# A change to a kernel

A Trainium2 kernel in raw Bass. Each change is traced through the code before it is run; then its result is given, and at the end why.

## The inputs

From the reference program:

~~~python
D_MODEL = 1024
BATCH = 1
SEQ = 512
DEPTH = 2
HEAD_DIM = 64
MLA_HEADS = 8
MLA_NOPE = 64
MLA_ROPE = 32
MLA_V = 64
MLA_Q_LORA = 384
MLA_KV_LORA = 256
ROPE_THETA = 10000.0
SWA_HEADS = 8
SWA_KV_HEADS = 2
SWA_WINDOW = 128
REL_BUCKETS = 32
REL_MAX_DIST = 128
FOX_HEADS = 16
D_FF = 4 * D_MODEL
D_PLE = 256
BLOCK_Q = 128
DN_ALPHA = (2 * DEPTH) ** 0.25
DN_BETA = (8 * DEPTH) ** -0.25
NORM_EPS = 1e-5
NEG_INF = -1e30
N_EVEN = (DEPTH + 1) // 2
N_ODD = DEPTH // 2
EVEN_SPLIT = (MLA_Q_LORA, MLA_KV_LORA, MLA_ROPE, SWA_HEADS * HEAD_DIM,
              SWA_KV_HEADS * HEAD_DIM, SWA_KV_HEADS * HEAD_DIM)
EVEN_IN = MLA_Q_LORA + MLA_KV_LORA + MLA_ROPE + (SWA_HEADS + 2 * SWA_KV_HEADS) * HEAD_DIM
EVEN_MIX = MLA_HEADS * MLA_V + SWA_HEADS * HEAD_DIM
ODD_SPLIT = (FOX_HEADS * HEAD_DIM, FOX_HEADS * HEAD_DIM, FOX_HEADS * HEAD_DIM, FOX_HEADS)
ODD_IN = 3 * FOX_HEADS * HEAD_DIM + FOX_HEADS
ODD_MIX = FOX_HEADS * HEAD_DIM
DEPTH_2 = 1
GLA_HEADS = 4
GLA_DK = 64
def setup_inputs(seed=0):
    out = dict(first_inputs(seed))
    for name, value in second_inputs(seed + 1).items():
        if name != "x":
            out[name + "_2"] = value
    return out
def setup_inputs(seed=0):
    import zlib
    import numpy as np
    out = dict(_drawn_inputs(seed))
    spreads = {}
    factors = {'ev_q_norm': 8.0,
     'ev_kv_norm': 8.0,
     'ev_sinks': 32.602,
     'ple_b_gate': 7.487,
     'b_gate_2': 8.0,
     'gla_norm_g_2': 7.882,
     'norm2_g_2': 4.797,
     'norm_f_g_2': 22.575,
     'rel_bias': 3.003}
    for name, (base, spread) in spreads.items():
        noise = np.random.default_rng([zlib.crc32(name.encode()), seed]).standard_normal(out[name].shape)
        drawn = base * np.exp(spread * noise) if base else spread * noise
        out[name] = __import__('jax').numpy.asarray(drawn.astype(out[name].dtype))
    for name, factor in factors.items():
        out[name] = (out[name] * factor).astype(out[name].dtype)
    return out
~~~

## The kernel

This version passes the check below. Parts that the changes do not touch are left out, as marked.

~~~python
from contextlib import ExitStack
import numpy as np
import concourse.bass as bass
from concourse import mybir
F32 = mybir.dt.float32
F32R = mybir.dt.float32r
ALU = mybir.AluOpType
ACT = mybir.ActivationFunctionType
P = 128
S = 512
T = S // P
D = 1024
KD = D // P
UNIT = 512
CHUNK = 2 * UNIT
RAW = 4
WS = 2
# ... lines 18 to 21 left out
HD = 64
MLA_H, SWA_H, FOX_H = 8, 8, 16
ROPE = 32
MLA_SCALE = (HD + ROPE) ** -0.5
Q_LORA, KV_LORA = 384, 256
# ... lines 27 to 38 left out
FIRST, CHUNKS = {}, 0
for _name, _n in STAGES:
    FIRST[_name] = CHUNKS
# ... lines 42 to 52 left out
E_FIRST = 6
E_FOX = 12
FOX0 = 16
# ... lines 56 to 78 left out
class Order:
    def __init__(self, engine, sem):
        self.engine, self.sem, self.n, self.extra = engine, sem, 0, 0
# ... lines 82 to 85 left out
    def mark(self, instruction):
        self.n += 1
        instruction.then_inc(self.sem, 1)
# ... lines 89 to 104 left out
def program(nc, d, out):
    ctx = ExitStack()
    with ctx:
        def sb(name, shape, dt=F32, at=ctx):
            return at.enter_context(nc.sbuf_tensor(name, shape, dt))
        def sem(name):
            return ctx.enter_context(nc.semaphore(name))
        X = sb("X", [P, T, D])
        XTH = sb("XTH", [P, KD, S], F32R)
        XTL = sb("XTL", [P, KD, S], F32R)
        RW = sb("RW", [P, RAW, CHUNK])
        WH = sb("WH", [P, WS, CHUNK], F32R)
        WL = sb("WL", [P, WS, CHUNK], F32R)
# ... lines 118 to 125 left out
        GAINS = sb("GAINS", [P, 7, KD])
# ... lines 127 to 130 left out
        RSTD = sb("RSTD", [P, T])
        MN = sb("MN", [P, 4, T])
        SM = sb("SM", [P, 4, T])
        ES = sb("ES", [P, 4, T])
        NB = sb("NB", [P, 4, T])
        PS = ctx.enter_context(nc.psum_tensor("PS", [P, 8, S], F32))
# ... lines 137 to 147 stand in the diff
        prepare.close()
        gates = ExitStack()
        STEPS = sb("STEPS", [P, 7 * P], at=gates)
        SWR = sb("SWR", [P, KD, RANK], at=gates)
        SWH = sb("SWH", [P, KD, P], F32R, at=gates)
# ... lines 153 to 158 left out
        gates.close()
        attend = ExitStack()
# ... lines 161 to 168 left out
        first = ExitStack()
        PB1 = sb("PB1", [P, 3, 1280], at=first)
        QM = sb("QM", [P, MLA_H, S], at=first)
        KMH = sb("KMH", [P, MLA_H, S], F32R, at=first)
        VM = sb("VM", [P, T, 512], at=first)
# ... lines 174 to 270 left out
        chunk_used = sem("chunk_used")
# ... lines 272 to 286 left out
        evac = sem("evacuated")
# ... lines 288 to 290 left out
        lat_turned = sem("latent_turned")
        lat_hi = sem("latent_hi")
        lat_lo = sem("latent_lo")
        k_rotated = sem("k_rotated")
        k_turned_hi = sem("k_rotated_hi")
# ... lines 296 to 301 stand in the diff
        vstaged = sem("values_staged")
        scored = sem("scored")
        masked = sem("masked")
        sunk = sem("sinks_exp")
        biased = sem("exp_biases")
# ... lines 307 to 399 left out
        def _(pool):
            own = Order(pool, pool_own)
            def cut(i, j):
                pool.wait_ge(landed[j % RAW], 16 * (j // RAW + 1) + 16 * i)
                if j >= WS:
                    pool.wait_ge(chunk_used, j - WS + 1 + RAW * i)
                pool.sem_inc(hi_split, 1)
                pool.tensor_scalar(WH[:, j % WS, :], RW[:, j % RAW, :], 1.0, 1.0,
                                   ALU.mult, ALU.mult).then_inc(hi_split, 1)
                pool.wait_ge(hi_split, 2 * (j + 1) + 2 * RAW * i)
                pool.tensor_tensor(WL[:, j % WS, :], RW[:, j % RAW, :], WH[:, j % WS, :].bitcast(F32),
                                   ALU.subtract).then_inc(lo_split, 1)
            def stage(hi, lo, src, done):
                own(pool.tensor_scalar(hi, src, 1.0, 1.0, ALU.mult, ALU.mult))
                pool.tensor_tensor(lo, src, hi.bitcast(F32), ALU.subtract).then_inc(done, 1)
            def stage_mla(h):
                s = h % 2
                stage(AQH[0:96, s, :], AQL[0:96, s, :], QM[0:96, h, :], staged)
# ... lines 418 to 424 left out
            def normalise(h):
                kind, s = kind_of(h), h % prob_slots(h)
                pool.wait_ge(summed, h + 1)
                at = (WINDOW_AT + [896]) if kind == "swa" else (CAUSAL_AT + [1280])
                for i in range(T - 1 if kind == "mla" else T):
                    p = probs(h)[:, at[i]:at[i + 1]]
                    x = pool.tensor_scalar(p, p, SM[:, s, i:i + 1], 1.0, ALU.mult, ALU.mult)
                x.then_inc(normed, 1)
            own(pool.memset(ONE[:, :], 1.0))
            for j in range(RAW):
                cut(0, j)
            over_chunks(pool, RAW, FIRST["out0"], cut)
# ... lines 437 to 448 stand in the diff
                    pool.wait_ge(scored, 4 * (h - 1))
                    if h == 4:
                        pool.wait_ge(evac, E_FIRST)
                    stage_mla(h)
                elif h % 2 == 0 and h < FOX0:
# ... lines 454 to 456 left out
                    else:
                        stage_queries(h // 2 % 2, QS[:, (h - MLA_H) // 2, :])
                normalise(s + 1)
                p = (s + 1) // 2
                if s % 2 and p < 6:
# ... lines 462 to 467 stand in the diff
            stage(AQH[:, 0, :], AQL[:, 0, :], QF[:, 0, :], staged)
            cut(0, c + 3)
            stage(AKH[:, 0, :], AKL[:, 0, :], KF[:, 0, :], staged)
            cut(0, c + 4)
            stage(AQH[:, 1, :], AQL[:, 1, :], QF[:, 1, :], staged)
            cut(0, c + 5)
            stage(AKH[:, 1, :], AKL[:, 1, :], KF[:, 1, :], staged)
            cut(0, c + 6)
            pool.wait_ge(evac, E_FOX - 1)
            stage_values(0, VF[:, :, 0:P])
            cut(0, c + 7)
            cut(0, c + 8)
            normalise(FOX0)
            for s in range(15):
                if s % 2 == 0 and s + 4 < FOX_H:
                    n = (s + 4) // 2
                    pool.wait_ge(scored, 4 * (FOX0 + s + 2))
                    stage_pair(n % 2, QF[:, n, :], KF[:, n, :])
                if s % 2:
                    n = (s + 1) // 2
                    if n >= 2:
                        pool.wait_ge(o_ready, FOX0 + 2 * n - 2)
                    stage_values(n % 2, VF[:, :, n * P:(n + 1) * P])
                normalise(FOX0 + s + 1)
            over_chunks(pool, FIRST["out1"] + WS - 1, CHUNKS, cut)
        @block.tensor
        def _(pe):
            def mm(o, a, b, start, stop):
                return pe.matmul(o, a, b, start=start, stop=stop)
            def occupy(bank, n):
                for _ in range(n):
                    mm(PS[:, bank, :].rearrange("p (t n) -> p t n", t=T), IDLE[:, :],
                       IDLE[:, :].unsqueeze(1).to_broadcast([P, T, P]), True, True)
            def mm3(o, ah, al, bh, bl, start, stop):
                mm(o, ah, bh, start, False)
                mm(o, ah, bl, False, False)
                return mm(o, al, bh, False, stop)
# ... lines 505 to 507 left out
            def features(c, bank, r=0, new=0, freed=None, steps=None):
                columns, k_tiles = (0, P, 2 * P, 3 * P), KD
                for k in range(k_tiles):
                    cc, u = c + k // 2, UNIT * (k % 2)
# ... lines 512 to 521 left out
                    if k % 2:
                        x.then_inc(chunk_used, 1)
# ... lines 524 to 526 left out
            def tokens(c, bank, h=XTH, l=XTL, k_tiles=KD, new=0, steps=None, freed=None):
                for k in range(k_tiles):
                    cc, u = c + k // 2, UNIT * (k % 2)
                    if new:
                        pe.wait_ge(xt_ready, KD * (new - 1) + k + 1)
                    if k % 2 == 0:
                        chunk(cc)
                    for t in range(T):
                        if freed is not None and k == 0:
                            pe.wait_ge(emb_z, freed + t + 1)
                        ts = slice(t * P, (t + 1) * P)
                        w = slice(u, u + UNIT)
                        x = mm3(PS[:, bank + t, :], h[:, k, ts], l[:, k, ts],
                                WH[:, cc % WS, w], WL[:, cc % WS, w], k == 0, k == k_tiles - 1)
                    if k % 2:
                        x.then_inc(chunk_used, 1)
                        if steps:
                            for step, t in steps[k // 2]:
                                step(t)
            def wide(c, r, h, l, first, order=(0, 1, 2, 3), late=None):
# ... lines 547 to 551 left out
                x.then_inc(chunk_used, 1)
            def wide_tile(t, c, h, l, first, last):
                ts = slice(t * P, (t + 1) * P)
# ... lines 555 to 559 left out
            def wide_end(c, a, b, parts_ready=None):
# ... lines 561 to 565 left out
                for t in range(T):
# ... lines 567 to 581 left out
                    x.then_inc(*((tile_done, 1) if t < T - 1 else (chunk_used, 2)))
# ... lines 583 to 587 left out
            def qk(h):
                kind, s = kind_of(h), item_slot(h)
                if h:
                    pe.wait_ge(staged, staged_count(h))
                else:
                    pe.wait_ge(first_staged, 1)
                    pe.wait_ge(keys_lo, 4)
                if h:
                    pe.wait_ge(masked, 4 * h)
                a = 0 if kind == "mla" else HD * (h % 2)
                rows = slice(a, a + (96 if kind == "mla" else HD))
                for step, (i, _) in enumerate(block_order(kind)):
                    k0 = max(0, i - 1) * P if kind == "swa" else 0
                    n = (i + 1) * P - k0
                    bank, col = (WINDOW_S if kind == "swa" else CAUSAL_S)[i]
                    q = slice(i * P, (i + 1) * P)
                    o = PS[:, bank, col:col + n]
                    if kind == "mla":
                        kh, kl = KMH[rows, h, 0:n], key_lo(h)[rows, 0, 0:n]
                    else:
                        kh, kl = AKH[rows, s, k0:k0 + n], AKL[rows, s, k0:k0 + n]
                    x = mm3(o, AQH[rows, s, q], AQL[rows, s, q], kh, kl, True, kind != "fox")
                    if kind != "fox":
                        x.then_inc(scored, 1)
                    elif step % 2:
                        for j, _ in CAUSAL_ORDER[step - 1:step + 1]:
                            bank, col = CAUSAL_S[j]
                            diagonal = slice(col + j * P, col + (j + 1) * P)
                            x = mm(PS[:, bank, diagonal], IDENT_R[:, :], TRI_R[:, :], False, True)
                            x.then_inc(scored, 1)
# ... lines 618 to 632 left out
            def pv(h):
# ... lines 634 to 639 left out
                if window:
                    for kb in (0, 2, 1, 3):
                        n = min(2, T - kb) * P
                        p = slice(WINDOW_T[kb], WINDOW_T[kb] + n)
                        x = mm3(PS[:, bank, kb * P:kb * P + n], AVH[:, v, kb, :], AVL[:, v, kb, :],
                                PTH[:, s, p], PTL[:, s, p], kb == 0, kb == 3)
                else:
                    for kb in range(T):
                        n = S - kb * P
                        p = slice(CAUSAL_T[kb], CAUSAL_T[kb] + n)
                        x = mm3(PS[:, bank, kb * P:S], AVH[:, v, kb, :], AVL[:, v, kb, :],
                                PTH[:, s, p], PTL[:, s, p], kb == 0, kb == 3)
                x.then_inc(o_ready, 1)
            def attend(first):
# ... lines 654 to 671 stand in the diff
                        pv(h - 1)
                pv(last)
            def boundary(b, embed=None):
                add, kind, n = BOUND[b]
                if kind and not add:
                    pe.wait_ge(emb_z, 16)
                    occupy(4, 18)
                for t in range(T):
                    if kind and add and t >= 2:
                        if kind == "rms":
                            pe.wait_ge(var_ready, 4 * n + t + 1)
                            occupy(2 * t, 8 if t == 2 else 2)
                        elif not embed or t == 2:
                            pe.wait_ge(yt_copied, 5 * b + 1)
                            occupy(0, 7 if t == 2 else 2)
                    elif not kind and t == T - 1:
                        occupy(2 * t, 5)
                    if kind and t < T - 1:
                        pe.wait_ge(centred, 3 * n + t + 1)
                    elif kind:
# ... lines 692 to 742 left out
            def embed_tile(c, layer, half, t):
# ... lines 744 to 749 left out
                ts = slice(t * P, (t + 1) * P)
# ... lines 751 to 755 left out
                if t == T - 1:
                    pe.wait_ge(emb_tile, 8 * layer + 4 * half + 4)
                    pe.sem_inc(chunk_used, 1)
# ... lines 759 to 763 left out
            def biases(n):
                pe.wait_ge(evac, 1)
# ... lines 766 to 777 left out
            for k in range(KD):
                cc, u = c + k // 2, UNIT * (k % 2)
# ... lines 780 to 782 left out
                for t in range(T):
                    ts = slice(t * P, (t + 1) * P)
# ... lines 785 to 789 left out
                if k % 2:
                    x.then_inc(chunk_used, 1)
            c = FIRST["ckv"]
            for k in range(KD):
                cc, u = c + k // 2, UNIT * (k % 2)
                if k % 2 == 0:
                    chunk(cc)
                for t in range(T):
                    if k == 0 and t == 3:
                        pe.wait_ge(evac, 1)
                    ts = slice(t * P, (t + 1) * P)
# ... lines 801 to 805 left out
                if k % 2:
                    x.then_inc(chunk_used, 1)
# ... lines 808 to 811 left out
            for k in range(KD):
                cc, u = c + k // 2, UNIT * (k % 2)
                if k % 2 == 0:
                    chunk(cc)
                for m in range(4):
                    if k == 0 and m == 3:
                        pe.wait_ge(evac, 2)
                    w = slice(u + P * m, u + P * (m + 1))
                    x = mm3(PS[:, (6 + m) % 8, :], WH[:, cc % WS, w], WL[:, cc % WS, w],
                            XTH[:, k, :], XTL[:, k, :], k == 0, k == KD - 1)
                if k % 2:
                    x.then_inc(chunk_used, 1)
            pe.wait_ge(evac, 2)
            pe.wait_ge(lat_normed, 1)
            for n, f in enumerate(LATENTS):
                if n == 4:
                    pe.wait_ge(evac, 3)
# ... lines 829 to 831 left out
            pe.wait_ge(lat_lo, 2)
            chunk(FIRST["kn"])
            for k in range(2):
                for m in range(4):
                    w = slice(UNIT * k + P * m, UNIT * k + P * (m + 1))
# ... lines 837 to 866 stand in the diff
                boundary(b)
                hidden(FIRST[name_up], groups, g0, b + 2)
                down(FIRST[name_down], k_tiles, groups, g0, k0)
            block_end(0, "out0", "up0", "down0", 8, 0, 32, 0)
            boundary(1, lambda t: embed_tile(FIRST["ple0"], 0, 0, t))
# ... lines 872 to 875 left out
            def forget_logits(_):
                pe.wait_ge(evac, 7)
                pe.wait_ge(gates_z, 1)
                for k in range(KD):
                    x = mm3(PS[:, 0, :], SWH[:, k, :], SWL[:, k, :], XTH[:, k, :], XTL[:, k, :],
# ... lines 881 to 888 left out
            def forget_sums(_):
                pe.wait_ge(evac, 8)
# ... lines 891 to 905 left out
            pe.wait_ge(evac, 9)
            tokens(chunk0 + 16, 0)
            pe.wait_ge(evac, 10)
            def first_scores(h):
                pe.wait_ge(evac, E_FOX - 1)
# ... lines 911 to 919 left out
            def low_rank(_):
                pe.wait_ge(evac, 13)
# ... lines 922 to 935 left out
            pe.wait_ge(evac, 14)
# ... lines 937 to 1008 left out
        def _(ve):
            own = Order(ve, ve_own)
            M, A, SUB, MAX, MIN = ALU.mult, ALU.add, ALU.subtract, ALU.max, ALU.min
            def spread(ap, n, at=1):
                shape = list(ap.shape)
                return ap.unsqueeze(at).to_broadcast(shape[:at] + [n] + shape[at:])
# ... lines 1015 to 1017 left out
            for j in range(4):
                w = slice(2 * j, 2 * j + 2)
                ve.wait_ge(xt_hi, j + 1)
                ve.tensor_tensor(XTL[:, w, :], XS[:, w, :], XTH[:, w, :].bitcast(F32), SUB).then_inc(xt_ready, 2)
# ... lines 1022 to 1025 left out
            ve.tensor_scalar(NSINK[:, :], SINK[:, :], -1.0, None, M).then_inc(consts_made, 1)
            ve.wait_ge(chunk_used, FIRST["ckv"])
            ve.tensor_copy(KS[:, :], PS[:, 0, :])
            ve.tensor_copy(CQ[:, :, 0:Q_LORA], PS[:, 4:8, 0:Q_LORA]).then_inc(evac, 1)
            ve.wait_ge(evac, 1)
            for t in range(T):
                ve.bn_stats(CBN[:, t, :], CQ[:, t, 0:Q_LORA])
            for n in range(4):
                ve.wait_ge(bias_made, n + 1)
                ve.tensor_scalar(QM[:, 2 * n:2 * n + 2, 0:3 * P], PS[:, 6:8, 0:3 * P], -1.0, None,
                                 M).then_inc(bias_out, 1)
            ve.wait_ge(chunk_used, FIRST["qs"])
            rope_k, rope_s = ROPET[HD:96, :], ROPET[96:P, :]
# ... lines 1039 to 1041 left out
            ve.tensor_copy(CQ[:, :, Q_LORA:], PS[:, 1:5, 0:KV_LORA]).then_inc(evac, 1)
            ve.wait_ge(evac, 2)
            ve.tensor_tensor(ROT[HD:96, 2, :], ROT[HD:96, 0, :], ROT[HD:96, 1, :], A).then_inc(k_rotated, 1)
# ... lines 1045 to 1050 left out
            own(ve.tensor_tensor(CMV[:, :, 0], CMV[:, :, 0], CMV[:, :, 0], M))
            ve.tensor_tensor(CMV[:, :, 1], CMV[:, :, 0], CMV[:, :, 1], A).then_inc(lat_sq, 1)
            ve.wait_ge(lat_std, 1)
            own(ve.reciprocal(CRS[:, :], CSTD[:, :]))
            for j in range(8):
                w = slice(0, Q_LORA) if j < T else slice(Q_LORA, Q_LORA + KV_LORA)
                x = ve.tensor_scalar(CQ[:, j % T, w], CQ[:, j % T, w], CRS[:, j:j + 1], None, M)
            x.then_inc(lat_normed, 1)
            ve.wait_ge(chunk_used, FIRST["kn"])
            ve.tensor_scalar(QS[:, 2:4, :], PS[:, 0:2, :], -HD ** -0.5, None, M)
            ve.tensor_scalar(QS[:, 0:2, :], PS[:, 6:8, :], -HD ** -0.5, None, M).then_inc(evac, 1)
            for n, f in enumerate(LATENTS):
                ve.wait_ge(lat_hi, n + 1)
                ve.scalar_tensor_tensor(CTL[:, f, :], PS[:, 2 + n, :], GAIN[:, f:f + 1],
                                        CTH[:, f, :].bitcast(F32), M, SUB).then_inc(lat_lo, 1)
            ve.wait_ge(k_turned_hi, 1)
            ve.tensor_tensor(key_lo(0)[HD:96, 0, :], ROT[HD:96, 2, :], KMH[HD:96, 0, :].bitcast(F32),
                             SUB).then_inc(k_turned_lo, 1)
            for e in range(2):
                ve.wait_ge(plain_out, 2 + e)
                for m in range(0, T, 2):
                    h = 2 * m + e
                    ve.tensor_tensor(key_lo(h, 3)[0:HD, 0::2, :], PS[HD * e:HD * (e + 1), m:m + 2, :],
# ... lines 1074 to 1100 stand in the diff
                if kind == "swa":
                    ve.wait_ge(sunk, h - 7)
                    own(ve.tensor_tensor(SM[:, s, :], SM[:, s, :], ES[:, s, :], A))
                ve.reciprocal(SM[:, s, :], SM[:, s, :]).then_inc(summed, 1)
            def mask(h):
                kind, s = kind_of(h), h % prob_slots(h)
                if h >= FOX0 + 4:
                    ve.wait_ge(turned, h - 3)
                elif h >= 3:
                    ve.wait_ge(turned, min(h - 2, FOX0))
                if kind == "fox":
                    ve.wait_ge(bc_landed[h % 2], 16 * ((h - FOX0) // 2 + 1))
                for i, in_bank in block_order(kind):
                    n = min(i + 1, 2) * P if kind == "swa" else (i + 1) * P
                    at = (WINDOW_AT if kind == "swa" else CAUSAL_AT)[i]
                    bank, col = (WINDOW_S if kind == "swa" else CAUSAL_S)[i]
                    init = 3e38
                    if kind == "mla":
                        other = MASKROW[:, S - n:S]
                    elif kind == "swa":
                        g = swa_head(h)
                        other, init = BIAS[:, g, 2 * P - n:2 * P], NSINK[:, g:g + 1]
                    else:
                        other = BC[:, h % 2, 0:n]
                    ve.wait_ge(scored, 4 * h + in_bank)
                    x = ve.tensor_tensor_reduce(out=probs(h)[:, at:at + n], in0=PS[:, bank, col:col + n],
                                                in1=other, scale=1.0, scalar=init, op0=A, op1=MIN,
                                                accum_out=MN[:, s, i:i + 1])
                    x.then_inc(masked, 1)
            def exp_bias(h):
                if h >= FOX0:
                    s = h % prob_slots(h)
                    ve.wait_ge(masked, 4 * (h + 1))
                    cq = CTOK[:, :, h - FOX0:h - FOX0 + 1]
                    nb, mn = (v[:, s, :].unsqueeze(2) for v in (NB, MN))
                    own(ve.tensor_tensor(nb, mn, cq, SUB))
                    ve.tensor_tensor(nb, nb, cq, A).then_inc(biased, 1)
# ... lines 1138 to 1141 left out
                                 PTH[:, h % 2, 0:n].bitcast(F32), SUB).then_inc(pt_lo, 1)
            def out_lo(h):
                rows, tile = slice(HD * (h % 2), HD * (h % 2 + 1)), out_tile(h)
                ve.wait_ge(o_hi, h + 1)
                ve.tensor_tensor(XTL[rows, tile, :], PS[rows, 6 + h % 2, :],
# ... lines 1147 to 1159 stand in the diff
                        exp_bias(h + 2)
                    if h < last:
                        sums(h + 1)
# ... lines 1163 to 1168 stand in the diff
            added = [0]
            def affine(n, t):
                if t < T - 1:
                    ve.wait_ge(centred, 3 * n + t + 1)
                else:
                    ve.wait_ge(last_centred, n + 1)
                own(ve.tensor_tensor(X[:, t, :], X[:, t, :], G[:, 0, :], M))
                ve.tensor_tensor(X[:, t, :], X[:, t, :], G[:, 1, :], A).then_inc(y_ready, 1)
            def boundary(b, end, embedding_layer=None):
                add, kind, n = BOUND[b]
                layer = kind == "layer"
                def residual(t):
                    if add:
                        if t < T - 1:
                            ve.wait_ge(tile_done, 3 * added[0] + t + 1)
                        else:
                            ve.wait_ge(chunk_used, end)
                        a = ALPHA if layer else 1.0
                        if layer:
                            sums = PSF[:, D * t:D * (t + 1)]
                            own(ve.scalar_tensor_tensor(sums, X[:, t, :], a, sums, M, A,
                                                        accum_out=MV[:, t, 0:1]))
                            ve.tensor_scalar(MV[:, t, 0:1], MV[:, t, 0:1], -1.0 / D, None,
                                             M).then_inc(var_ready, 1)
                        else:
                            ve.scalar_tensor_tensor(X[:, t, :], X[:, t, :], a, PSF[:, D * t:D * (t + 1)],
                                                    M, A).then_inc(var_ready, 1)
                def scale(t):
# ... lines 1197 to 1199 left out
                def normed_tile(t):
                    x, scale_t, done = X[:, t, :], RSTD[:, t:t + 1], last_centred if t == T - 1 else centred
                    if layer:
                        ve.tensor_scalar(x, PSF[:, D * t:D * (t + 1)], MV[:, t, 0:1], scale_t,
                                         A, M).then_inc(done, 1)
                    elif b < 7:
                        ve.wait_ge(var_ready, 4 * n + t + 1)
                        ve.tensor_scalar(YN[:, t, :], x, scale_t, None, M).then_inc(done, 1)
                    else:
                        ve.wait_ge(vec_landed, 144)
                        ve.wait_ge(var_ready, 4 * n + t + 1)
                        ve.scalar_tensor_tensor(x, x, scale_t, G[:, 0, :], M, M).then_inc(y_ready, 1)
# ... lines 1212 to 1243 left out
            def squares(c, r0, g, r):
                ve.wait_ge(chunk_used, c + 4 * (g + 1) + 8 * r)
# ... lines 1246 to 1260 left out
            def gated_hidden(c, r0):
                def one(g, bank, r):
                    ve.wait_ge(gated, g + 1 + 2 * r)
                    h = HT[:, bass.ds(2 * g + 4 * r, 2), :]
                    ve.tensor_tensor(h, PS[:, bank + 2:bank + 4, :], GT[:, :, :], M).then_inc(relued, 1)
# ... lines 1266 to 1279 left out
            def split_hidden(c, k_tiles):
                with ve.Fori(0, k_tiles // 2 - 1) as r:
                    own.extra = 2 * r
                    for k in (2, 3):
                        ve.wait_ge(chunk_used, c + k - 1 + 2 * r)
# ... lines 1285 to 1293 left out
            def embedding(c, layer, b):
                for half in range(2):
                    w = slice(UNIT * half, UNIT * (half + 1))
                    n = 8 * layer + 4 * half
                    ve.wait_ge(chunk_used, c + 4 * half + 5)
                    for t in range(T):
                        ve.tensor_tensor(SG[:, t, :], PS[:, 4 + t, :], BG[:, w], A).then_inc(emb_z, 1)
# ... lines 1301 to 1304 left out
                    for t in range(T):
                        ve.wait_ge(emb_tile, n + t + 1)
                        ve.wait_ge(emb_sig, n + t + 1)
                        ve.tensor_tensor(SG[:, t, :], SG[:, t, :], PS[:, t, :], M).then_inc(emb_x, 1)
# ... lines 1309 to 1324 left out
            def pad_parts(hi, lo, src, done):
# ... lines 1326 to 1328 left out
                ve.tensor_tensor(lo[:, :, 0:RANK], src[:, :, :], hi[:, :, 0:RANK].bitcast(F32), SUB).then_inc(done, 1)
# ... lines 1330 to 1332 left out
            ve.wait_ge(chunk_used, c + 4)
            ve.tensor_scalar(QF[:, 0:4, :], PS[:, 0:4, :], -HD ** -0.5, None, M).then_inc(evac, 1)
# ... lines 1335 to 1340 left out
            ve.scalar_tensor_tensor(LA[:, :], LZ[:, :], -1.0, LZ[:, :], M, MAX).then_inc(gates_z, 1)
            ve.wait_ge(gates_ln, 1)
            ve.scalar_tensor_tensor(LF[:, :], LZ[:, :], 0.0, LA[:, :], MIN, SUB).then_inc(gates_log, 1)
            ve.wait_ge(chunk_used, c + 8)
            ve.tensor_scalar(QF[:, 4:8, :], PS[:, 4:8, :], -HD ** -0.5, None, M).then_inc(evac, 1)
# ... lines 1346 to 1348 left out
            ve.wait_ge(chunk_used, c + 12)
            ve.tensor_copy(KF[:, 0:4, :], PS[:, 0:4, :]).then_inc(evac, 1)
            ve.wait_ge(chunk_used, c + 16)
            ve.tensor_copy(KF[:, 4:8, :], PS[:, 4:8, :]).then_inc(evac, 1)
            ve.wait_ge(chunk_used, c + 20)
            ve.tensor_copy(VF[:, :, 0:UNIT], PS[:, 0:4, :]).then_inc(evac, 1)
# ... lines 1355 to 1370 left out
            ve.wait_ge(chunk_used, c + 4)
            ve.tensor_scalar(QG[:, :, :], PS[:, 0:2, :], DK ** -0.5, None, M)
            ve.tensor_copy(KG[:, :, :], PS[:, 2:4, :]).then_inc(evac, 1)
# ... lines 1374 to 1381 left out
            ve.wait_ge(chunk_used, c + 8)
            own(ve.tensor_copy(VH[:, :, :], PS[:, 4:8, :]))
            ve.tensor_tensor(VL[:, :, :], PS[:, 4:8, :], VH[:, :, :].bitcast(F32), SUB).then_inc(evac, 1)
# ... lines 1385 to 1440 left out
            def norm_output(t):
# ... lines 1442 to 1449 left out
                ve.tensor_tensor(OMV[:, :, 1], OMV[:, :, 0], OMV[:, :, 1], A).then_inc(out_sq, 1)
# ... lines 1451 to 1456 left out
                ve.tensor_tensor(OT[:, t, :], OT[:, t, :], GG[:, t, :], M).then_inc(out_gated, 1)
# ... lines 1458 to 1486 left out
            for f in range(T):
                ve.wait_ge(mix_out, 12 + f + 1)
                ve.tensor_tensor(CV[:, f, :], CV[:, f, :], QK[:, f, :], M).then_inc(conv_done, 1)
# ... lines 1490 to 1497 left out
        def _(act):
            own = Order(act, act_own)
            F = ACT
            def load(o, i, done):
                act.dma_start(o, i).then_inc(done, 16)
# ... lines 1503 to 1505 left out
            for j in range(4):
                w = slice(2 * j, 2 * j + 2)
                act.wait_ge(xs_landed[j], 16)
                act.copy(XTH[:, w, :], XS[:, w, :]).then_inc(xt_hi, 1)
# ... lines 1510 to 1514 left out
            load(ROPET[:, :], d["rope"], const_landed)
# ... lines 1516 to 1521 left out
            act.dma_start(d["bias_rows"], QM[:, :, 0:3 * P]).then_inc(bias_stored, 16)
# ... lines 1523 to 1525 left out
            act.copy(KMH[HD:96, 0, :], ROT[HD:96, 2, :]).then_inc(k_turned_hi, 1)
            act.wait_ge(lat_sq, 1)
            act.activation(CSTD[:, :], CMV[:, :, 1], F.Sqrt, bias=EPS[:, 0:1]).then_inc(lat_std, 1)
            def spread_key(o, i, n):
                return act.copy(o, i.bitcast(F32).unsqueeze(1).to_broadcast([96 - HD, n, S]))
            act.wait_ge(k_turned_hi, 1)
            spread_key(KMH[HD:96, 1:, :], KMH[HD:96, 0, :], MLA_H - 1)
            for n, f in enumerate(LATENTS):
                act.wait_ge(lat_turned, n + 1)
                act.activation(CTH[:, f, :], PS[:, 2 + n, :], F.Copy, scale=GAIN[:, f:f + 1]).then_inc(lat_hi, 1)
            act.wait_ge(k_turned_lo, 1)
            spread_key(XTH[HD:96, T + 1:, :], key_lo(0)[HD:96, 0, :], T - 1)
            spread_key(XTL[HD:96, T:, :], key_lo(0)[HD:96, 0, :], T).then_inc(plain_out, 1)
# ... lines 1539 to 1554 stand in the diff
                bias = NB if kind == "fox" else MN
                if kind == "fox":
                    act.wait_ge(biased, h + 1 - FOX0)
                for done, (i, _) in enumerate(block_order(kind)):
                    if kind != "fox":
                        act.wait_ge(masked, 4 * h + done + 1)
                    p = probs(h)[:, at[i]:at[i + 1]]
                    act.activation(p, p, F.Exp, bias=bias[:, s, i:i + 1], scale=-1.0,
                                   accum_out=SM[:, s, i:i + 1]).then_inc(expd, 1)
                if kind == "swa":
                    g = swa_head(h)
                    act.activation(ES[:, s, :], MN[:, s, :], F.Exp, bias=SINK[:, g:g + 1]).then_inc(sunk, 1)
            def normalise_last(h):
                if h < MLA_H:
                    act.wait_ge(summed, h + 1)
                    p = probs(h)[:, CAUSAL_AT[T - 1]:1280]
                    act.activation(p, p, F.Copy,
                                   scale=SM[:, h % prob_slots(h), T - 1:T]).then_inc(last_normed, 1)
            def probs_hi(h):
# ... lines 1574 to 1576 left out
                    act.wait_ge(o_ready, h - 1)
                act.copy(PTH[:, h % 2, 0:n], PSF[:, 3 * S:3 * S + n]).then_inc(pt_hi, 1)
            def out_hi(h):
                rows, tile = slice(HD * (h % 2), HD * (h % 2 + 1)), out_tile(h)
                act.wait_ge(o_ready, h + 1)
                act.copy(XTH[rows, tile, :], PS[rows, 6 + h % 2, :]).then_inc(o_hi, 1)
# ... lines 1583 to 1593 stand in the diff
                    probs_hi(h)
                    if h + 2 <= last:
                        exps(h + 2)
                    if h < last:
                        normalise_last(h + 1)
# ... lines 1599 to 1606 left out
            def boundary(b):
                add, kind, n = BOUND[b]
                layer = kind == "layer"
                def deviation(t):
                    act.wait_ge(var_ready, 4 * n + t + 1)
                    if layer:
                        own(act.activation(YN[:, t, :], PSF[:, D * t:D * (t + 1)], F.Square,
                                           bias=MV[:, t, 0:1], accum_out=MV[:, t, 1:2]))
                    else:
                        own(act.activation(YN[:, t, :], X[:, t, :], F.Square, accum_out=MV[:, t, 1:2]))
                    act.activation(STD[:, t:t + 1], MV[:, t, 1:2], F.Sqrt, scale=1.0 / D,
                                   bias=EPS[:, 0 if layer else 1:1 if layer else 2]).then_inc(std_ready, 1)
                def copy_out(t, ks=slice(0, KD)):
                    act.wait_ge(x_turned, 4 * b + t + 1)
                    src = PSF[:, D * t:D * (t + 1)].rearrange("p (k n) -> p k n", k=KD)
                    act.copy(YT[:, ks, t * P:(t + 1) * P], src[:, ks, :]).then_inc(yt_copied, 1)
# ... lines 1623 to 1627 left out
                if b < 7:
                    copy_out(T - 2)
                    copy_out(T - 1, slice(0, KD // 2))
                    if kind:
                        act.wait_ge(yt_copied, 5 * b + 4)
                        for k in range(1, KD):
# ... lines 1634 to 1637 left out
                            if layer:
                                x = act.activation(y, y, F.Identity, bias=BIASES[:, n, k:k + 1],
                                                   scale=GAINS[:, n, k:k + 1])
# ... lines 1641 to 1645 left out
            def embedding_inputs(layer, tiles_split):
# ... lines 1647 to 1650 left out
                act.copy(EH[:, :, :], ER[:, :, :]).then_inc(emb_hi, 1)
            def embedding(layer):
                for half in range(2):
                    for t in range(T):
                        act.wait_ge(emb_z, 8 * layer + 4 * half + t + 1)
                        act.activation(SG[:, t, :], SG[:, t, :], F.Sigmoid).then_inc(emb_sig, 1)
# ... lines 1657 to 1671 left out
            act.activation(LA[:, :], LA[:, :], F.Ln, bias=1.0).then_inc(gates_ln, 1)
# ... lines 1673 to 1691 left out
            act.activation(GA[:, :, :], GA[:, :, :], F.Ln, bias=1.0).then_inc(gla_act, 1)
            act.wait_ge(chunk_used, FIRST["gla"] + 12)
            for t in range(T):
                act.activation(GG[:, t, :], PS[:, t, :], F.Silu).then_inc(mix_out, 1)
            act.wait_ge(gla_prep, 5)
            ends = BT[:, :, :].rearrange("p f (n c) -> p f n c", c=GCH)[:, :, :, GCH - 1]
            act.activation(QI[:, :, :], BT[:, :, :], F.Exp).then_inc(gla_act, 1)
            act.activation(DEC[:, :, :], ends, F.Exp)
            act.activation(KI[:, :, :], BT[:, :, :], F.Exp, scale=-1.0).then_inc(gla_act, 1)
            act.activation(KK[:, :, :], KK[:, :, :], F.Exp).then_inc(gla_act, 1)
            def copy_banks(o, chunks):
                act.wait_ge(chunk_used, chunks)
                for m in range(4):
                    act.copy(o[:, m, :], PS[:, m, :]).then_inc(mix_out, 1)
            def output_out(t):
                act.wait_ge(gla_out, t + 1)
                act.copy(OT[:, t, :], PS[:, 6, :]).then_inc(out_copied, 1)
            def output_std(t):
                act.wait_ge(out_sq, t + 1)
                act.activation(OSTD[:, :], OMV[:, :, 1], F.Sqrt, bias=EPS[:, 1:2]).then_inc(out_std, 1)
# ... lines 1712 to 1724 left out
            for f in range(T):
                act.wait_ge(conv_done, f + 1)
                act.copy(XTH[:, 4 + f, :], CV[:, f, :]).then_inc(conv_hi, 1)
            boundary(6)
            vectors(7)
            def gate(g, bank, r):
                if g:
                    act.wait_ge(relued, 16 + g + 2 * r)
                act.wait_ge(chunk_used, FIRST["ffn"] + 4 * (g + 1) + 8 * r)
                act.activation(GT[:, :, :], PS[:, bank:bank + 2, :], F.Silu).then_inc(gated, 1)
# ... lines 1735 to 1739 left out
def units(w):
    r, n = w.shape
    return w.reshape(r // P, P, n // UNIT, UNIT).transpose(0, 2, 1, 3)
def by_group(w):
    return units(w).transpose(1, 0, 2, 3).reshape(-1, P, UNIT)
def by_row(w):
    return units(w).reshape(-1, P, UNIT)
def stream_of(i):
    w = i["ev_w_in"][0]
    c_q, c_kv, k_r, q_s, k_s, v_s = np.split(w, np.cumsum([Q_LORA, KV_LORA, ROPE, 512, P]), axis=1)
    swap = lambda v: np.concatenate([v[..., ROPE // 2:], v[..., :ROPE // 2]], -1)
    pairs = lambda v, ax: np.take(v, [j for p in range(4) for j in (p, p + 4)], axis=ax)
    q_s = pairs(q_s.reshape(D, SWA_H, HD), 1).reshape(D, 512)
    pad = np.zeros((D, 64), w.dtype)
    parts = [by_group(np.concatenate([c_q, k_s], 1)),
             by_group(np.concatenate([c_kv, v_s, k_r, swap(k_r), pad], 1)), by_group(q_s)]
# ... lines 1756 to 1763 stand in the diff
        up, down = i["w_up"][layer], i["w_down"][layer]
        g, e = i["ple_w_gate"][layer], i["ple_w_proj"][layer]
        out = [by_group(up), by_row(down)]
        for half in range(2):
            w = slice(UNIT * half, UNIT * (half + 1))
            out += [by_group(g[:, w]), by_group(e[:, w])] if half else [by_group(e[:, w]), by_group(g[:, w])]
        return out
    parts += [by_row(wo)] + dense(0)
    parts += [by_group(i["od_w_in"][0][:, :3 * D]), by_row(i["od_w_out"][0])] + dense(1)
    w = i["w_in_2"][0]
    parts += [by_group(np.concatenate([w[:, :1536], w[:, 2064:], w[:, 1552:2064]], 1)), by_row(i["w_out_2"][0])]
    gate, up = (i[n][0].reshape(D, D_FF2 // 256, 256) for n in ("w_ffn_gate_2", "w_ffn_up_2"))
    parts += [by_group(np.concatenate([gate, up], 2).reshape(D, 2 * D_FF2)), by_row(i["w_ffn_down_2"][0])]
    s = np.concatenate(parts, 0)
    return np.ascontiguousarray(s.reshape(CHUNKS, 2, P, UNIT).transpose(0, 2, 1, 3).reshape(CHUNKS, P, CHUNK))
def shape_constants():
# ... lines 1780 to 1787 left out
    rope = np.zeros((P, S), f)
    rope[64:96] = np.tile(np.cos(ang), (2, 1))
# ... lines 1790 to 1841 left out
~~~

## The check

Each version is built for the chip and then run in the instruction-level simulator with its race detector on. The run must end, and the outputs must be finite and agree with the reference within bounds. A version can fail by a data race, a semaphore race, a deadlock, NaN or inf, wrong values, a read of memory that it has not written, or a refusal by the build. The simulator fills memory that was never written with NaN and refuses most reads of bytes that still belong to an earlier tile.

## Change 1, to the kernel above

~~~diff
--- before.py
+++ after.py
@@ -137,11 +137,15 @@
         PSF = PS[:, :, :].rearrange("p b n -> p (b n)")
         TRI = MASKROW[:, S - P:S]
         prepare = ExitStack()
-        XS = sb("XS", [P, KD, S], at=prepare)
+        inputs = ExitStack()
+        XS = sb("XS", [P, KD, S], at=inputs)
+        inputs.close()
+        _queries = sb("KEEP_QUERIES", [P, 4, S], at=prepare)
+        ROT = sb("ROT", [P, 4, S], at=prepare)
         CQ = sb("CQ", [P, T, Q_LORA + KV_LORA], at=prepare)
         CTH = sb("CTH", [P, 5, S], F32R, at=prepare)
         CTL = sb("CTL", [P, 5, S], F32R, at=prepare)
-        ROT = sb("ROT", [P, 4, S], at=prepare)
+        _probs = sb("KEEP_PROBS", [P, 4, S], at=prepare)
         ONEHOT = sb("ONEHOT", [BUCKETS + 1, 3 * P], at=prepare)
         REL = sb("REL", [BUCKETS + 1, SWA_H], at=prepare)
         ROPET = sb("ROPET", [P, S], at=prepare)
@@ -296,6 +300,9 @@
         k_turned_lo = sem("k_rotated_lo")
         keys_lo = sem("keys_lo")
         queries_out = sem("queries_out")
+        values_out = sem("values_out")
+        queries_summed = sem("queries_summed")
+        late_rotated = sem("late_rotated")
         plain_out = sem("plain_out")
         first_staged = sem("first_staged")
         staged = sem("staged")
@@ -437,12 +444,12 @@
             pool.wait_ge(plain_out, 4)
             pool.wait_ge(first_staged, 1)
             stage_mla(1)
-            cut(0, FIRST["out0"])
-            pool.wait_ge(plain_out, 6)
+            pool.wait_ge(plain_out, 5)
             stage_values(0, VM[:, :, 0:P])
+            normalise(0)
             pool.wait_ge(scored, 4)
+            pool.wait_ge(queries_summed, 1)
             stage_mla(2)
-            normalise(0)
             for s in range(15):
                 h = s + 3
                 if h < MLA_H:
@@ -462,6 +469,8 @@
                     if p >= 2:
                         pool.wait_ge(o_ready, 2 * p - 2)
                     stage_values(p % 2, VM[:, :, p * P:(p + 1) * P] if p < 4 else VS[:, :, :])
+                if s == 12:
+                    cut(0, FIRST["out0"])
             c = FIRST["fox"] + 16
             over_chunks(pool, FIRST["out0"] + WS - 1, c + 3, cut)
             pool.wait_ge(evac, E_FOX - 3)
@@ -654,18 +663,18 @@
                 last = first + 15
                 if first == 0:
                     occupy(3, 8)
-                    qk(first)
-                    occupy(3, 6)
-                    qk(first + 1)
-                    occupy(3, 5)
                 for h in range(first, last + 1):
-                    if h == 1:
-                        occupy(7, 7)
                     if h + 2 <= last:
                         qk(h + 2)
                     if h == FOX0:
                         pe.wait_ge(evac, E_FOX)
+                    elif h == 0:
+                        pe.wait_ge(plain_out, 6)
+                        pe.wait_ge(late_rotated, 1)
                     if h == first + 1:
+                        if first == 0:
+                            pe.wait_ge(plain_out, 7)
+                            pe.wait_ge(evac, 5)
                         occupy(7, 5)
                     turn(h)
                     if h > first:
@@ -837,30 +846,41 @@
                     x = mm3(PS[:, m, :], WH[:, FIRST["kn"] % WS, w], WL[:, FIRST["kn"] % WS, w],
                             CTH[:, 3 + k, :], CTL[:, 3 + k, :], k == 0, k == 1)
             x.then_inc(chunk_used, 1)
-            for n in range(6):
-                half, k = n // 3, n % 3
+            def late_piece(n):
                 cc, u = FIRST["uq"] + n // 2, UNIT * (n % 2)
-                if k == 0:
-                    if half:
-                        pe.wait_ge(plain_out, 3)
-                        pe.wait_ge(keys_lo, 4)
-                    else:
-                        pe.wait_ge(lat_lo, 5)
                 if n % 2 == 0:
                     chunk(cc)
                 for m in range(4):
                     w = slice(u + P * m, u + P * (m + 1))
-                    x = mm3(PS[:, 4 * (1 - half) + m, :], WH[:, cc % WS, w], WL[:, cc % WS, w],
-                            CTH[:, k, :], CTL[:, k, :], k == 0, k == 2)
+                    if n in (3, 4):
+                        k, ts = n - 3, slice(P * m, P * (m + 1))
+                        x = mm3(PS[:, m, :], CTH[:, 3 + k, ts], CTL[:, 3 + k, ts],
+                                WH[:, cc % WS, u:u + UNIT], WL[:, cc % WS, u:u + UNIT], k == 0, k == 1)
+                    else:
+                        k = n if n < 3 else n - 5
+                        x = mm3(PS[:, 4 + m, :], WH[:, cc % WS, w], WL[:, cc % WS, w],
+                                CTH[:, k, :], CTL[:, k, :], k == 0, k == 2)
                 if n % 2:
                     x.then_inc(chunk_used, 1)
                 elif n == 2:
                     x.then_inc(queries_out, 1)
+                elif n == 4:
+                    x.then_inc(values_out, 1)
+            pe.wait_ge(lat_lo, 5)
+            for n in range(3):
+                late_piece(n)
+            pe.wait_ge(plain_out, 3)
+            pe.wait_ge(keys_lo, 4)
+            late_piece(3)
+            late_piece(4)
             pe.wait_ge(plain_out, 4)
             pe.wait_ge(evac, 4)
-            tokens(FIRST["vm"], 4, CTH[:, 3:5, :], CTL[:, 3:5, :], 2)
+            late_piece(5)
+            late_piece(6)
             pe.wait_ge(plain_out, 5)
-            pe.wait_ge(evac, 5)
+            qk(0)
+            late_piece(7)
+            qk(1)
             attend(0)
             def block_end(b, name_out, name_up, name_down, groups, g0, k_tiles, k0):
                 outward(FIRST[name_out], 16 if b == 0 else 32)
@@ -1074,27 +1094,28 @@
                                      KMH[0:HD, h:h + 3:2, :].bitcast(F32), SUB).then_inc(keys_lo, 1)
             ve.wait_ge(bias_landed, 16)
             ve.wait_ge(plain_out, 1)
-            def rope(half):
-                b, hs = slice(4 * (1 - half), 4 * (1 - half) + 4), slice(4 * half, 4 * half + 4)
-                own.mark(ve.scalar_tensor_tensor(ROT[HD:96, :, :], PS[96:P, b, :], -MLA_SCALE,
-                                                 spread(rope_s, 4), M, M))
-                ve.scalar_tensor_tensor(QM[HD:96, hs, :], PS[HD:96, b, :], -MLA_SCALE, spread(rope_k, 4),
-                                        M, M).then_inc(evac, 1)
+            def turned_part(h, n):
+                return ROT[HD:96, h % 4:h % 4 + n, :]
+            def rope(h, n, done):
+                b, hs = slice(4 + h % 4, 4 + h % 4 + n), slice(h, h + n)
+                own.mark(ve.scalar_tensor_tensor(turned_part(h, n), PS[96:P, b, :], -MLA_SCALE,
+                                                 spread(rope_s, n), M, M))
+                ve.scalar_tensor_tensor(QM[HD:96, hs, :], PS[HD:96, b, :], -MLA_SCALE, spread(rope_k, n),
+                                        M, M).then_inc(done, 1)
                 own.settled()
-                ve.wait_ge(evac, 4 + half)
             def rope_sum(h, n):
                 q = QM[HD:96, h:h + n, :]
-                return ve.tensor_tensor(q, q, ROT[HD:96, h % 4:h % 4 + n, :], A)
+                return ve.tensor_tensor(q, q, turned_part(h, n), A)
             ve.wait_ge(queries_out, 1)
-            rope(0)
-            own(rope_sum(0, 4))
+            rope(0, 4, evac)
+            ve.wait_ge(evac, 4)
+            own(rope_sum(0, 2))
             ve.wait_ge(plain_out, 4)
             own(ve.tensor_copy(AQH[0:96, 0, :], QM[0:96, 0, :]))
             ve.tensor_tensor(AQL[0:96, 0, :], QM[0:96, 0, :], AQH[0:96, 0, :].bitcast(F32),
                              SUB).then_inc(first_staged, 1)
-            ve.wait_ge(chunk_used, FIRST["uq"] + 3)
-            rope(1)
-            own(rope_sum(4, 2))
+            rope_sum(2, 2).then_inc(queries_summed, 1)
+            ve.wait_ge(queries_summed, 1)
             def sums(h):
                 kind, s = kind_of(h), h % prob_slots(h)
                 ve.wait_ge(expd, 4 * (h + 1))
@@ -1147,13 +1168,18 @@
                                  XTH[rows, tile, :].bitcast(F32), SUB).then_inc(o_lo, 1)
             def attend(first):
                 last = first + 15
-                for h in (first, first + 1):
-                    mask(h)
-                    exp_bias(h)
-                    if h == 0:
-                        rope_sum(6, 2).then_inc(evac, 1)
-                        ve.wait_ge(evac, E_FIRST)
-                sums(first)
+                mask(first)
+                exp_bias(first)
+                if first == 0:
+                    sums(first)
+                    ve.wait_ge(chunk_used, FIRST["out0"])
+                    rope(4, 2, late_rotated)
+                mask(first + 1)
+                exp_bias(first + 1)
+                if first == 0:
+                    rope(6, 2, evac)
+                else:
+                    sums(first)
                 for h in range(first, last + 1):
                     if h + 2 <= last:
                         mask(h + 2)
@@ -1163,6 +1189,11 @@
                     if h >= first + 2:
                         out_lo(h - 2)
                     probs_lo(h)
+                    if h == 0:
+                        ve.wait_ge(late_rotated, 1)
+                        ve.wait_ge(evac, 5)
+                        rope_sum(4, 4).then_inc(evac, 1)
+                        ve.wait_ge(evac, E_FIRST)
                 out_lo(last - 1)
                 out_lo(last)
             attend(0)
@@ -1539,16 +1570,13 @@
             act.wait_ge(chunk_used, FIRST["uq"])
             for e in range(2):
                 act.copy(KMH[0:HD, e::2, :], PS[HD * e:HD * (e + 1), 0:4, :]).then_inc(plain_out, 1)
-            for half in range(2):
-                b = slice(4 * (1 - half), 4 * (1 - half) + 4)
-                if half:
-                    act.wait_ge(chunk_used, FIRST["uq"] + 3)
-                else:
-                    act.wait_ge(queries_out, 1)
-                act.activation(QM[0:HD, 4 * half:4 * half + 4, :], PS[0:HD, b, :], F.Copy,
-                               scale=-MLA_SCALE).then_inc(plain_out, 1)
-            act.wait_ge(chunk_used, FIRST["out0"])
-            act.copy(VM[:, :, :], PS[:, 4:8, :]).then_inc(plain_out, 1)
+            def queries(h, n):
+                b = slice(4 + h % 4, 4 + h % 4 + n)
+                act.activation(QM[0:HD, h:h + n, :], PS[0:HD, b, :], F.Copy, scale=-MLA_SCALE).then_inc(plain_out, 1)
+            act.wait_ge(queries_out, 1)
+            queries(0, 4)
+            act.wait_ge(values_out, 1)
+            act.copy(VM[:, :, :], PS[:, 0:4, :]).then_inc(plain_out, 1)
             def exps(h):
                 kind, s = kind_of(h), h % prob_slots(h)
                 at = (WINDOW_AT + [896]) if kind == "swa" else (CAUSAL_AT + [1280])
@@ -1583,11 +1611,16 @@
             def attend(first):
                 last = first + 15
                 exps(first)
+                if first == 0:
+                    normalise_last(first)
+                    act.wait_ge(chunk_used, FIRST["out0"])
+                    queries(4, 2)
                 exps(first + 1)
-                if first == FOX0:
+                if first == 0:
+                    queries(6, 2)
+                else:
                     act.wait_ge(chunk_used, FIRST["fox"] + 24)
                     act.copy(VF[:, :, UNIT:], PS[:, 4:8, :]).then_inc(evac, 1)
-                normalise_last(first)
                 for h in range(first, last + 1):
                     if h >= first + 2:
                         out_hi(h - 2)
@@ -1756,8 +1789,8 @@
     uq = i["ev_w_uq"][0].reshape(Q_LORA, MLA_H, HD + ROPE)
     uq = np.concatenate([uq, swap(uq[..., HD:])], -1).reshape(Q_LORA, MLA_H * P)
     ukv = i["ev_w_ukv"][0].reshape(KV_LORA, MLA_H, 2, HD)
-    parts += [by_group(ukv[:, :, 0].reshape(KV_LORA, 512)), by_group(uq),
-              by_group(ukv[:, :, 1].reshape(KV_LORA, 512))]
+    uq, values = by_group(uq), by_group(ukv[:, :, 1].reshape(KV_LORA, 512))
+    parts += [by_group(ukv[:, :, 0].reshape(KV_LORA, 512)), uq[:3], values, uq[3:]]
     wo = i["ev_w_out"][0]
     wo = np.concatenate([wo[:512], pairs(wo[512:].reshape(SWA_H, HD, D), 0).reshape(512, D)], 0)
     def dense(layer):
~~~

### Trace

1. Hunks in order.
   - Layout: XS moves to a scope that is closed at once. KEEP_QUERIES takes its first half, ROT its second. KEEP_PROBS takes ROT's old place.
   - Semaphores: three added (values_out, queries_summed, late_rotated).
   - Pool: the `out0` cut moves to s == 12, stage_values(0) waits for plain_out 5, and normalise(0) goes before stage_mla(2).
   - PE attend: the first two qk calls leave, and waits for plain_out 6/7, late_rotated and evac 5 enter.
   - PE main: eight `late_piece` calls, values to banks 0-3, queries to banks 4-7.
   - DVE: rope takes (h, n, done); the sums and attend are rearranged.
   - ACT: queries(0,4), values, then queries(4,2) and (6,2) inside attend.
   - Host: stream order becomes uq[:3], values, uq[3:].

2. Does the stream match the pieces? by_group(uq) gives group 0 k=0..2, then group 1 k=0..2, and the values give 2 units. Units are therefore 0-2 queries 0-3, 3-4 values, 5-7 queries 4-7: eight units, four chunks, as before (3+1). Piece 2 has k=2 (stop) and pieces 3, 4 have k=0, 1. Pieces 5, 6, 7 have k=0, 1, 2 from `n - 5`. chunk() is called at n=0, 2, 4, 6 and chunk_used rises at n=1, 3, 5, 7, ending at FIRST["out0"]. The value pieces use the latent slice as stationary and the unit as moving, the form `tokens` has. Counts agree.

3. Bank reuse on PE. Pieces 0-2 fill banks 4-7. Pieces 3-4 overwrite banks 0-3, which held the keys; the readers are ACT's two KMH copies (plain_out 2, 3) and the DVE keys_lo operations (4), and both are awaited. Piece 5 overwrites banks 4-7 after plain_out 4 (ACT queries) and evac 4 (DVE rope; its first instruction is earlier on that FIFO queue). qk(0) writes score banks after plain_out 5, the values copy. The turned scores are read from `PSF[:, 3 * S:...]`, banks 3-5, and outputs are at 6 + h % 2, leaving 0-2 for 1280 score columns. The CAUSAL_S table itself is left out.

4. Could turn(0) or pv(0) hit banks 4-7 before the late queries are read? turn(0) is preceded by plain_out 6 and late_rotated, covering ACT and DVE reads of banks 4, 5. occupy(7,5) and pv(0) come at h=1, after plain_out 7 and evac 5, covering banks 6, 7. occupy(3,8) comes after plain_out 5. ACT reads partitions 0-63 while DVE reads 64-127; the Trainium skill's PSUM page says different quadrants of one bank do not collide. Closed by those four waits.

5. Is there a cycle at the start of attention?
   - PE runs pieces 5, 6, qk(0), 7, qk(1). qk(0) needs first_staged (DVE, before attend).
   - Piece 6 needs the cut of chunk uq+3, which waits for chunk_used uq+2, given by piece 3.
   - qk(1) needs masked 4 and stage_mla(1), which needs plain_out 4 and first_staged.
   - DVE runs mask(0), then sums(0) (expd 4, from ACT exps(0)), then waits for chunk_used out0 from piece 7, ahead of qk(1). It then runs rope(4,2), mask(1) on scored 8, rope(6,2).
   - ACT normalise_last(0) needs summed 1.
   - Pool reaches stage_mla(2) after normalise(0), scored 4 and queries_summed, all available.
   - qk(2) needs masked 8 and that stage; turn(0) follows.
   - DVE mask(2) needs scored 12; sums(1) needs ACT exps(1), already issued; probs_lo(0) needs turn(0). No cycle.

6. Late sums. evac goes 3, 4 (rope 0), 5 (rope 6), 6 (rope_sum(4,4)) = E_FIRST, and QF takes 7 as before. rope_sum(4,4) waits for late_rotated and evac 5, and own.settled() covers the ROT writes. rope(4,2) overwrites ROT slots 0, 1 after own(rope_sum(0,2)); slots 2, 3 are overwritten after the queries_summed wait.

7. Does stage_mla(4) read QM rows 0-63 before ACT writes them? Pool at s=1 has already run normalise(1) at s=0, which waits for summed 2, hence expd 8, from exps(1), behind queries(4,2) on ACT. The PSUM page calls ScalarE's queue strict FIFO. stage_mla(6) at s=3 follows normalise(3), so expd 16, behind queries(6,2). Ordered, by a long chain.

8. Staging of heads 1-3. stage_mla(1) needs head 1 summed: rope_sum(0,2) precedes first_staged, and Pool waits for it. stage_mla(2) waits for queries_summed, which covers heads 2 and 3, and scored 4 frees slot 0.

9. Memory overlay, in KiB within the shared region. KEEP_QUERIES 0-8, ROT 8-16, CQ 16-26, CTH 26-36, CTL 36-46, KEEP_PROBS 46-54, ONEHOT and REL to about 55.5, ROPET to 57.5. The total equals the old one, since the old XS filled 0-16 and the old ROT 46-54. ROT now covers XS's second half: XS is read by ACT and DVE before xt_ready, and ROT is written after the projections. The `attend` buffers in the omitted lines would, from the visible shapes, be AQ 8, AK 8, AV 8, PT 20, putting PB1 at 44-59.

10. Under that layout, what is live when each is written? AQH/AQL lie over KEEP_QUERIES. AKH/AKL lie over ROT and are wanted only for h >= 8, after evac 6. PTH/PTL lie over CTH/CTL and are written after turn(0), itself after piece 7. probs(0) at 44-49 covers CTL slot 4, last read by piece 4, and mask(0) waits for scored from the later qk(0). probs(1) at 49-54 lies in KEEP_PROBS. probs(2) covers ROPET, last read by rope(6,2), which DVE issues and settles before mask(2). The old order, rope_sum(6,2) before mask(1), fits the same placement.

11. The moved cut. It waits for chunk_used out0 - 1, already met, and lo_split keeps its order. over_chunks starts at out0 + 1 afterwards. The first reader is PE's outward, after attention. A wait on a load queued behind this cut during attention would matter, but none is printed.

12. The FOX call: `else: sums(first)` and ACT's VF copy remain; normalise_last is empty for h >= MLA_H. Dropping it there changes nothing.

13. No fault was found. The riskiest new accesses are the late matmuls reading CTH/CTL while attention buffers fill, closed by scored after piece 4 and turned after piece 7, and Pool's read of QM rows 0-63 for heads 4-7, closed through `pool.wait_ge(summed, h + 1)`. The residual risk is the omitted attend layout. The forecast is a pass.

Verdict before the run: it passes the check (chance of passing: 85 in 100).

### Result

The version failed with a data race.

~~~text
RaceCondition: Single-core race (core 0)
WRITE(PB1) without proper synchronization with prior op READ(ROPET) which is DVE instruction #88, but this WRITE is only synchronized with DVE instructions through #87.
Prior Instruction I-8539 : DVE TensorScalarPtr out=[dt.float32@QM_set+265216:[[4096, 32], [1, 1024]]] in=[dt.float32@PS_set+265216:[[4096, 32], [1, 1024]], -0.10206207261596575, dt.float32@ROPET_set+32768:[[512, 32], [0, 2], [1, 512]]] op0=AluOpType.mult reverse0=False op1=AluOpType.mult reverse1=False apply_transpose=False is_tensor_scalar_addr=False is_scalar_tensor_tensor=True is_tensor_tensor_scan=False negate_second_output=False  update:S[evacuated]++1
Current Instruction I-8542 : DVE TENSOR_TENSOR_REDUCE_ADD_MIN wait:S[scored]>=9 out=[dt.float32@PB1_set+3328:[[3840, 128], [1, 512]], dt.float32@MN_set+11:[[16, 128], [1, 1]]] in=[dt.float32@PS_set+512:[[4096, 128], [1, 512]], dt.float32@MASKROW_set:[[512, 128], [1, 512]], 300000000000000000000000000000000000000, 1] isa_opcode=174 verify=True op_name=TENSOR_TENSOR_REDUCE_ADD_MIN rd1_en=True subdim=0 shape=CustomDveShape.TTSS imm2=0.0 row=1 perf_max=0 stateful=False 
~~~

## Trying a fix

The message sets mask(2), writing the third 1280-column slot of `PB1` at column 2560 + 768 = 3328, against DVE #88. #88 is the second instruction of `rope(6, 2, evac)`, which reads `ROPET` and increments `evacuated`. `own.mark` covers only the rotation before it, #87, so `own.settled()` stops there. The old `rope` ended in `ve.wait_ge(evac, 4 + half)`; the change removed it and restored one only after `rope(0, 4, evac)`. The wait for evac 5 in the `h == 0` branch comes after `mask(h + 2)`. Issue order does not retire #88's read. DVE must await evac 5 before mask(2). A wait directly after `rope(6, 2, evac)` does this; `rope(4, 2, late_rotated)` needs none of its own, since its `ROPET` reads precede #88 on DVE.

~~~diff
--- before.py
+++ after.py
@@ -1179,4 +1179,5 @@
                 if first == 0:
                     rope(6, 2, evac)
+                    ve.wait_ge(evac, 5)
                 else:
                     sums(first)
~~~

The fifth increment of evac is that of #88 itself, and the value is 4 before it, so mask(2) now starts only after both reads of `ROPET` by late ropes. The wait follows its own producer, which needs only piece 7 already counted by chunk_used, so no cycle arises and no count or space changes. The remaining risk is a hidden overlap in the left-out attend buffers or a later semaphore fault; the printed accesses appear ordered. Chance of passing: 84 in 100.

The patched version passed the check.

The run confirms the cause and shows no second fault; the patched version was not run on a chip. The patch cures the fault and gives up only overlap between the last late rope and `mask(2)`. The later `ve.wait_ge(evac, 5)` is now redundant. The forecast's "needs only piece 7" is too narrow: `mask(1)` comes before that rope on DVE and waits for qk(1)'s scores; still no cycle. Its "both reads of `ROPET` by late ropes" is miscounted: each of the two late ropes reads `ROPET` in both of its instructions, four reads in all, and the wait on #88's increment covers all four.

## Why change 1 failed

Completion must be shown by a wait or an explicit drain even between two instructions of one engine such as these on DVE: this comes from the message. Before the change the wait inside `rope` gave it after each second instruction. The `scored` wait adds nothing, since `mask(1)`, on which it rests, was issued before that rope. The Trainium skill's VectorE page measures a stale same-engine read after a write; this is a write after a read, so harm on a chip is unclear.

The trace in hindsight. Step 10 went wrong: "ROPET, last read by rope(6,2), which DVE issues and settles before mask(2)". It found the right overlay and the right pair, then assumed that `own.settled()` covers both instructions of `rope`.

Step 6 had credited settling only with "the ROT writes", which is the correct scope. The printed `mark` increments the order's own semaphore for the instruction passed to it, and the QM instruction is not passed to it.

Step 1 did not list the removal of `ve.wait_ge(evac, 4 + half)` from `rope`, and no step asked what that wait had protected.

Step 13 found no fault. It named the CTH/CTL reads and Pool's read of QM rows 0-63 as the riskiest accesses and passed over ROPET. The slot arithmetic of steps 9 and 10 agrees with the message.

To carry over. When a completion wait moves out of a helper that issues several instructions, check which semaphore each one signals. The next write over an overlaid operand, where the reading and the writing instruction are both compute on one engine, must come after a wait that rests, directly or through a chain of other engines' waits, on the reading instruction's own signal or on that of a later compute instruction of the same engine, or after an explicit drain between them.
